# A change to a kernel

A Trainium2 kernel in Tile. Each change is traced through the code before it is run; then its result is given, and at the end why.

## The inputs

From the reference program:

~~~python
D_MODEL = 1024
BATCH = 1
SEQ = 512
DEPTH = 2
DA_HEADS = 4
DA_QK_DIM = 64
DA_V_DIM = 2 * DA_QK_DIM
RET_HEADS = 4
RET_QK_DIM = 64
RET_V_DIM = 64
RET_CHUNK = 128
SC_WIDTH = 256
SC_GROUPS = 4
CONV_W = 3
D_FF = 2816
REL_BUCKETS = 32
REL_MAX_DIST = 128
ROPE_THETA = 10000.0
Q_BLOCK = 128
EPS = 1e-6
N_BRANCH = 3
DA_QK_W = DA_HEADS * 2 * DA_QK_DIM
DA_V_W = DA_HEADS * DA_V_DIM
RET_QK_W = RET_HEADS * RET_QK_DIM
RET_V_W = RET_HEADS * RET_V_DIM
IN_SPLITS = (DA_QK_W, DA_QK_W, DA_V_W,
             RET_QK_W, RET_QK_W, RET_V_W, RET_V_W,
             SC_WIDTH, SC_WIDTH, SC_WIDTH,
             N_BRANCH * D_MODEL)
IN_WIDTH = 2 * DA_QK_W + DA_V_W + 2 * RET_QK_W + 2 * RET_V_W + 3 * SC_WIDTH + N_BRANCH * D_MODEL
kernel_name = "hybrid_gated_diffattn_retention_shortconv"
_drawn_inputs = setup_inputs
def setup_inputs(seed: int = 0) -> dict:
    key = jax.random.key(seed)
    ks = jax.random.split(key, 24)
    f32 = jnp.float32
    nrm = lambda k, shape, s: jax.random.normal(k, shape, f32) * s
    gain = lambda k, shape: 1.0 + 0.05 * jax.random.normal(k, shape, f32)
    return {
        "x": nrm(ks[0], (BATCH, SEQ, D_MODEL), 1.0),
        "rel_bias": nrm(ks[1], (REL_BUCKETS, DA_HEADS), 0.5),
        "norm_mix_g": gain(ks[2], (DEPTH, D_MODEL)),
        "w_in": nrm(ks[3], (DEPTH, D_MODEL, IN_WIDTH), D_MODEL ** -0.5),
        "b_gate": nrm(ks[4], (DEPTH, N_BRANCH * D_MODEL), 0.02),
        "da_q_norm_g": gain(ks[5], (DEPTH, DA_QK_DIM)),
        "da_k_norm_g": gain(ks[6], (DEPTH, DA_QK_DIM)),
        "da_lambda": nrm(ks[7], (DEPTH, 4, DA_QK_DIM), 0.1),
        "da_subln_g": gain(ks[8], (DEPTH, DA_V_DIM)),
        "ret_norm_g": gain(ks[9], (DEPTH, RET_V_DIM)),
        "sc_conv_w": nrm(ks[10], (DEPTH, CONV_W, SC_WIDTH), CONV_W ** -0.5),
        "sc_conv_b": nrm(ks[11], (DEPTH, SC_WIDTH), 0.02),
        "w_branch_da": nrm(ks[12], (DEPTH, DA_V_W, D_MODEL), DA_V_W ** -0.5),
        "w_branch_ret": nrm(ks[13], (DEPTH, RET_V_W, D_MODEL), RET_V_W ** -0.5),
        "w_branch_sc": nrm(ks[14], (DEPTH, SC_WIDTH, D_MODEL), SC_WIDTH ** -0.5),
        "w_out": nrm(ks[15], (DEPTH, D_MODEL, D_MODEL), 0.5 * D_MODEL ** -0.5),
        "norm_ffn_g": gain(ks[16], (DEPTH, D_MODEL)),
        "w_ffn_in": nrm(ks[17], (DEPTH, D_MODEL, 2 * D_FF), D_MODEL ** -0.5),
        "ffn_conv_w": nrm(ks[18], (DEPTH, CONV_W, D_FF), CONV_W ** -0.5),
        "ffn_conv_b": nrm(ks[19], (DEPTH, D_FF), 0.02),
        "w_ffn_out": nrm(ks[20], (DEPTH, D_FF, D_MODEL), 0.5 * D_FF ** -0.5),
    }
def setup_inputs(seed=0):
    import zlib
    import numpy as np
    out = dict(_drawn_inputs(seed))
    spreads = {}
    factors = {'b_gate': 8.0,
     'da_q_norm_g': 3.538,
     'da_k_norm_g': 3.935,
     'da_subln_g': 3.94,
     'ret_norm_g': 4.405,
     'sc_conv_b': 7.136,
     'ffn_conv_b': 7.273}
    for name, (base, spread) in spreads.items():
        noise = np.random.default_rng([zlib.crc32(name.encode()), seed]).standard_normal(out[name].shape)
        drawn = base * np.exp(spread * noise) if base else spread * noise
        out[name] = __import__('jax').numpy.asarray(drawn.astype(out[name].dtype))
    for name, factor in factors.items():
        out[name] = (out[name] * factor).astype(out[name].dtype)
    return out
~~~

## The kernel

This version passes the check below.

~~~python
import math
from contextlib import ExitStack
import numpy as np
import concourse.bass as bass
import concourse.tile as tile
from concourse import mybir
from concourse.masks import make_identity
from concourse._compat import with_exitstack
F32 = mybir.dt.float32
F32R = mybir.dt.float32r
I32 = mybir.dt.int32
AF = mybir.ActivationFunctionType
ALU = mybir.AluOpType
AX = mybir.AxisListType
PSUM = bass.MemoryType.PSUM
DRAM = bass.MemoryType.DRAM
P = 128
D = 1024
S = 512
DEPTH = 2
KT = D // P
ST = S // P
H = 4
DFF = 2816
FT = DFF // P
GROUPS = (5, 9, 8)
AHEAD = (2, 1, 1)
EARLY = (2, 5)
HALF = S // 2
BUCKETS = 32
MAX_DIST = 128
EPS = 1e-6
BIG = 1.0e30
NTU = 30
STATS = 2
WARM = 11
SINGLE = 1
FILL = 80
SOME = 5
COVER = 3.9
DONE = object()
HL = 3
NN = 9
G_MIX, G_FFN, B_GATE, G_Q, G_K, G_SUB, G_RET = 0, 8, 16, 40, 41, 42, 43
SC_W, SC_B, FF_W, FF_B, NPAR = 44, 50, 52, 118, 140
@with_exitstack
def trunk(ctx, tc, xT, wr, wh, wt, wda, wret, wsc, wo, wf, w2, par, lamp, relb, onehot, mask, rope, gtab, out):
    nc = tc.nc
    V, A, G, T = nc.vector, nc.scalar, nc.gpsimd, nc.tensor
    cp = ctx.enter_context(tc.tile_pool(name="cp", bufs=1))
    wp = ctx.enter_context(tc.tile_pool(name="wp", bufs=3))
    tp = ctx.enter_context(tc.tile_pool(name="tp", bufs=1))
    sp = ctx.enter_context(tc.tile_pool(name="sp", bufs=4))
    ctx.enter_context(tc.tile_pool(name="edge", bufs=1, side="right")).tile([P, 8], F32, name="edge")
    phase = [None]
    pm = ctx.enter_context(tc.tile_pool(name="pm", bufs=4, space=PSUM))
    pa = ctx.enter_context(tc.tile_pool(name="pa", bufs=4, space=PSUM))
    dr = ctx.enter_context(tc.tile_pool(name="dr", bufs=1, space=DRAM))
    def temp(name, w=S):
        return tp.tile([P, w], F32, tag="s", name=name, bufs=6, padded_shape=[P, S])
    def gslot(name):
        return phase[0].tile([P, S], F32, tag="g", name=name, bufs=9)
    def pairN(name):
        return tp.tile([P, 2, S], F32R, tag="N", name=name, bufs=NN)
    def pairA(name, w=S):
        return phase[0].tile([P, 2, w], F32R, tag="aT", name=name, bufs=2, padded_shape=[P, 2, S])
    def slotX(name):
        return tp.tile([P, 2, S], F32R, tag="x", name=name, bufs=KT)
    def wide(name, dt=F32R):
        return tp.tile([P, ST, 256], dt, tag="N", name=name, bufs=NN)
    def run(steps):
        for _ in steps:
            pass
    def weave(first, second):
        due = 0.0
        for _ in first:
            due += COVER
            while due > 0.0:
                cost = next(second, None)
                if cost is None:
                    break
                due -= cost
        run(second)
    def staggered(tasks):
        t = 0
        while tasks:
            live = []
            for start, task in tasks:
                if start <= t and next(task, DONE) is DONE:
                    continue
                live.append((start, task))
            tasks = live
            t += 1
            yield
    def small(n, name):
        return sp.tile([P, n], F32, tag=f"s{n}", name=name, bufs=8)
    def main(name):
        return pm.tile([P, S], F32, tag="main", name=name)
    def aux(name):
        return pa.tile([P, S], F32, tag="aux", name=name)
    starting = [True]
    def ordered(i):
        if starting[0]:
            tc.keep_in_program_order(i)
        return i
    def load_w(src, name):
        n = int(np.prod(src.shape[1:]))
        with tc.high_priority():
            raw = wp.tile([P, n], F32, tag="raw", bufs=4, name="raw_" + name, padded_shape=[P, D])
            ordered(nc.sync.dma_start(raw if len(src.shape) == 2 else raw.rearrange("p (b n) -> p b n", b=src.shape[1]), src))
        return raw
    def split_w(raw, name):
        n = int(np.prod(raw.shape[1:]))
        with tc.high_priority():
            tag, bufs = ("", HL) if 2 * n > D else ("b", 2)
            hi, lo = [
                wp.tile([P, n], F32R, tag=t + tag, name=f"{t}_{name}", padded_shape=[P, D if n > D // 2 else D // 2], bufs=bufs)
                for t in ("hi", "lo")
            ]
            flat = len(raw.shape) == 2
            h, w = [t if flat else t.rearrange("p (b n) -> p b n", b=raw.shape[1]) for t in (hi, lo)]
            A.copy(h, raw)
            V.tensor_tensor(w, raw, h.bitcast(F32), ALU.subtract)
        return hi, lo
    def weights(src, name):
        return split_w(load_w(src, name), name)
    def mm3(o, a, b, start, stop, more=False, queue=False):
        for i, (p, q) in enumerate(((0, 0), (0, 1), (1, 0))):
            t = T.matmul(o, a[p], b[q], start=start and i == 0, stop=stop and i == 2, skip_group_check=more)
            if queue:
                tc.keep_in_program_order(t)
    def split(src, hi, lo, g=None):
        if g is None:
            A.copy(hi, src)
            V.tensor_tensor(lo, src, hi.bitcast(F32), ALU.subtract)
        else:
            A.activation(hi, src, AF.Copy, scale=g)
            V.scalar_tensor_tensor(lo, src, g, hi.bitcast(F32), ALU.mult, ALU.subtract)
        return hi, lo
    def split2(src, t, g=None):
        n = src.shape[-1]
        return split(src, t[:, 0, :n], t[:, 1, :n], g)
    ident = cp.tile([P, P], F32, name="ident")
    ones = cp.tile([P, P], F32, name="ones")
    cp.tile([P, FILL], F32, name="fill")
    x = [cp.tile([P, S], F32, name=f"x{k}") for k in range(KT)]
    mask_t = cp.tile([P, P], F32, name="mask_t")
    make_identity(nc, ident)
    G.memset(ones, 1.0)
    warm = cp.tile([P, 32], F32, name="warm")
    A.activation(warm[:, 0:1], ones[:, 0:1], AF.Tanh)
    ps = pa.tile([P, S], F32, tag="aux", name="ps_warm")
    for _ in range(WARM):
        T.matmul(ps[:, :P], ones, ones, start=True, stop=True)
    pars = [cp.tile([P, NPAR], F32, name=f"par{l}") for l in range(DEPTH)]
    with tc.high_priority():
        ordered(nc.sync.dma_start(pars[0], par[0]))
    def load_x(k):
        with tc.high_priority():
            ordered(nc.sync.dma_start(x[k], xT[:, k]))
    gtab_t = cp.tile([P, ST, 8], F32, name="gtab_t")
    def constants():
        for l in range(1, DEPTH):
            nc.sync.dma_start(pars[l], par[l])
        nc.sync.dma_start(gtab_t, gtab)
        nc.sync.dma_start(mask_t, mask)
    line = dr.tile([H, 640], F32, name="line")
    def biases():
        rb = cp.tile([BUCKETS + 1, 16], F32, name="rb")[:, :H]
        V.memset(rb[BUCKETS : BUCKETS + 1], -BIG)
        G.dma_start(rb[:BUCKETS], relb)
        for a, b in ((0, 512), (512, 640)):
            oh = temp(f"oh{a}", b - a)[: BUCKETS + 1]
            G.dma_start(oh, onehot[:, a:b])
            ps = aux(f"psb{a}")
            T.matmul(ps[:H, : b - a], rb, oh, start=True, stop=True)
            row = temp(f"line{a}", b - a)[:H]
            V.tensor_copy(row, ps[:H, : b - a])
            G.dma_start(line[:, a:b], row)
    pads = [cp.tile([P, S + 2], F32, name=f"pad{i}") for i in range(2)]
    for t in pads:
        G.memset(t[:, 0:2], 0.0)
    def rsqrt(f, v, n, name):
        t = sp.tile([P, n], F32, tag=f"nt{n}", name=f"nt{name}", bufs=2)
        V.tensor_scalar(t.bitcast(I32), v.bitcast(I32), 1, None, ALU.logical_shift_right)
        V.tensor_scalar(f.bitcast(I32), t.bitcast(I32), -1.0, float(0x5F3759DF), ALU.mult, ALU.add)
        for _ in range(3):
            V.scalar_tensor_tensor(t, f, -0.5, f, ALU.mult, ALU.mult)
            V.tensor_tensor(t, t, v, ALU.mult)
            V.scalar_tensor_tensor(f, t, 1.5, f, ALU.add, ALU.mult)
    def split_x(l, which, name, k):
        return split2(x[k], slotX(f"xs{k}{name}"), pars[l][:, which + k : which + k + 1])
    def norm_x(name):
        *_, last = norm_steps(name)
        return last
    pinned, turned, late = [False], [None], ExitStack()
    def begin(i):
        if pinned[0]:
            tc.keep_in_program_order(i)
        return i
    def norm_steps(name):
        ss = temp(f"ss{name}")
        A.activation(ss, x[0], AF.Square)
        for k in range(1, KT):
            sq = temp(f"sq{k}{name}")
            A.activation(sq, x[k], AF.Square)
            V.tensor_tensor(ss, ss, sq, ALU.add)
        ps = aux(f"pss{name}")
        for st in range(ST):
            i = T.matmul(ps[:, st : st + 1], ss[:, st * P : (st + 1) * P], ones[:, 0:1], start=True, stop=True)
            if not st:
                begin(i)
        yield i
        ms = small(4, f"ms{name}")
        V.tensor_scalar(ms, ps[:, 0:4], 1.0 / D, EPS, ALU.mult, ALU.add)
        r = sp.tile([P, 4], F32, tag="r", name=f"r{name}", bufs=2)
        rsqrt(r, ms, 4, name)
        pr = transposes(lambda st: r[:, st : st + 1].broadcast_to([P, P]), f"pr{name}")
        rB = sp.tile([P, S], F32, tag="rB", name=f"rB{name}", bufs=1)
        A.copy(rB, pr)
        yield r, rB
    def project(xg, ps, w, at=None, between=None):
        for k, xk in enumerate(xg):
            if k == at:
                pinned[0] = True
                late.enter_context(tc.issue_after(between().ins))
                pinned[0] = False
            sl = slice(k * P, (k + 1) * P)
            mm3(ps, (w[0][:, sl], w[1][:, sl]), xk, k == 0, k == len(xg) - 1)
    def rms_cols(sq, n, scale, name):
        ms = small(n, f"ms{name}")
        V.tensor_reduce(ms, sq, AX.X, ALU.add)
        V.tensor_scalar(ms, ms, scale, EPS, ALU.mult, ALU.add)
        f = small(n, f"f{name}")
        rsqrt(f, ms, n, name)
        return f
    def transposes(src, name):
        ps = aux(name)
        for st in range(ST):
            i = T.transpose(ps[:, st * P : (st + 1) * P], src(st), ident)
            if not st:
                begin(i)
        turned[0] = i
        return ps
    def conv(dst, padt, wcol, bcol):
        A.activation(dst, padt[:, 2 : S + 2], AF.Identity, bias=bcol, scale=wcol(2))
        V.scalar_tensor_tensor(dst, padt[:, 1 : S + 1], wcol(1), dst, ALU.mult, ALU.add)
        V.scalar_tensor_tensor(dst, padt[:, 0:S], wcol(0), dst, ALU.mult, ALU.add)
    def layer(l):
        with tc.tile_pool(name=f"mix{l}", bufs=1, reuse_waits="tile", side="right") as mp:
            phase[0] = mp
            mix(l, mp)
        with tc.tile_pool(name=f"ffn{l}", bufs=1, reuse_waits="tile", side="right") as fp:
            ffn(l, fp)
    def mix(l, mp):
        pt = pars[l]
        L = f"L{l}"
        klz = mp.tile([P, 2, S], F32R, name=f"klz{L}")
        state = mp.tile([P, 2, ST - 1, P], F32R, name=f"state{L}")
        qz = [mp.tile([P, ST, 2, P], F32R, name=f"qz{a}{L}") for a in range(2)]
        rope_t = mp.tile([P, 2, ST, 64], F32, name=f"rope{L}")
        bias_t = mp.tile([P, H, S], F32, name=f"bias{L}")
        G.memset(state.bitcast(F32), 0.0)
        G.memset(klz.bitcast(F32), 0.0)
        for t in qz:
            G.memset(t.bitcast(F32), 0.0)
        def back(h, n):
            at = bias_t[:, h, n - 1 : n]
            return bass.AP(at.tensor, at.offset, [at.ap[0], (-1, n)])
        def tables():
            at = line[:, 0:1]
            G.dma_start(bias_t, bass.AP(at.tensor, at.offset, [[1, P], [640, H], [1, S]]))
        lam_init = 0.8 - 0.6 * math.exp(-0.3 * l)
        xg = []
        if l:
            xg = [split_x(l, G_MIX, f"m{L}", k) for k in range(KT)]
        def natural(src, w, name, evacuate):
            ps = [main(f"pn{name}{st}")[:, :w] for st in range(ST)]
            for u in range(4):
                for ks in (((2 * u,), (2 * u + 1,)) if u < SINGLE and len(xg) < KT else ((2 * u, 2 * u + 1),)):
                    new = range(len(xg), max(len(xg), KT if ks[-1] == 5 else ks[-1] + 1))
                    for k in new:
                        load_x(k)
                    cols = slice((ks[0] % 2) * w, (ks[-1] % 2 + 1) * w)
                    raw = load_w(src[u, :, cols], f"n{name}{ks[0]}")
                    with tc.high_priority():
                        for k in new:
                            xg.append(split_x(l, G_MIX, f"m{L}", k))
                    hi, lo = split_w(raw, f"n{name}{ks[0]}")
                    if len(xg) == KT:
                        starting[0] = False
                    for st in range(ST):
                        cols = slice(st * P, (st + 1) * P)
                        for j, k in enumerate(ks):
                            sl = slice(j * w, (j + 1) * w)
                            mm3(
                                ps[st],
                                (xg[k][0][:, cols], xg[k][1][:, cols]),
                                (hi[:, sl], lo[:, sl]),
                                k == 0,
                                k == KT - 1,
                            )
                        if ks[-1] == KT - 1:
                            evacuate(st, ps[st])
                yield w / 100.0
        rr = []
        g8 = lambda t: t.rearrange("p (g d) -> p g d", d=64)
        def evacuate_rqk(st, ps):
            pre = temp(f"pre{st}{L}")
            V.tensor_tensor(g8(pre), g8(ps), rret[:, st].unsqueeze(2).broadcast_to([P, 8, 64]), ALU.mult)
            t = gslot(f"rr{st}{L}")
            tb = temp(f"tb{st}{L}")
            cs = rope_t[:, 0, st].unsqueeze(1).broadcast_to([P, 8, 64])
            sn = rope_t[:, 1, st].unsqueeze(1).broadcast_to([P, 8, 64])
            V.tensor_tensor(g8(t), g8(pre), cs, ALU.mult)
            V.tensor_tensor(g8(tb)[:, :, 0:32], g8(pre)[:, :, 32:64], sn[:, :, 0:32], ALU.mult)
            V.tensor_tensor(g8(tb)[:, :, 32:64], g8(pre)[:, :, 0:32], sn[:, :, 32:64], ALU.mult)
            V.tensor_tensor(t, t, tb, ALU.add)
            rr.append(t)
        first = natural(wr[l, 0], S, f"rqk{L}", evacuate_rqk)
        for _ in range(STATS):
            next(first)
        if not l:
            for _ in range(3 - STATS):
                next(first)
            constants()
        nc.sync.dma_start(rope_t, rope)
        r, rB = norm_x(f"m{L}")
        r2 = small(4, f"r2{L}")
        V.tensor_tensor(r2, r, r, ALU.mult)
        V.tensor_scalar(r2, r2, 1.0 / 64, None, ALU.mult)
        rh = small(4, f"rh{L}")
        V.tensor_scalar(rh, r, 0.5, None, ALU.mult)
        rqk = sp.tile([P, ST, 2, 2], F32, tag="rqk", name=f"rqk{L}", bufs=2)
        rb_ = r.unsqueeze(2).broadcast_to([P, ST, 2])
        V.tensor_scalar(rqk[:, :, 0], rb_, -0.125, None, ALU.mult)
        V.tensor_scalar(rqk[:, :, 1], rb_, 1.0, None, ALU.mult)
        rret = sp.tile([P, ST, 8], F32, tag="rret", name=f"rret{L}", bufs=2)
        V.tensor_tensor(rret, gtab_t, r.unsqueeze(2).broadcast_to([P, ST, 8]), ALU.mult)
        run(first)
        if not l:
            biases()
        tables()
        lpt = temp(f"lam{L}", 256).rearrange("p (a d) -> p a d", d=64)
        G.dma_start(lpt, lamp[l].partition_broadcast(P))
        lp = temp(f"lp{L}", 128).rearrange("p (a d) -> p a d", a=2)
        V.tensor_tensor(lp, lpt[:, 0::2], lpt[:, 1::2], ALU.mult)
        ls = small(2, f"ls{L}")
        V.tensor_reduce(ls, lp, AX.X, ALU.add)
        A.activation(ls, ls, AF.Exp)
        nlam = sp.tile([P, 1], F32, tag="nlam", name=f"nlam{L}", bufs=2)
        V.tensor_tensor(nlam, ls[:, 1:2], ls[:, 0:1], ALU.subtract)
        V.tensor_scalar(nlam, nlam, -lam_init, None, ALU.add)
        rv = [pairN(f"rv{b}{L}").rearrange("p a (s e) -> p a s e", s=2) for b in range(2)]
        sg = wide(f"sg{L}", F32)
        def evacuate_rvg(st, ps):
            A.activation(sg[:, st], ps[:, 256:512], AF.Tanh, scale=rh[:, st : st + 1])
            split(ps[:, 0:256], rv[st // 2][:, 0, st % 2], rv[st // 2][:, 1, st % 2], r[:, st : st + 1])
            V.scalar_tensor_tensor(sg[:, st], sg[:, st], 1.0, ps[:, 256:512], ALU.add, ALU.mult)
        run(natural(wr[l, 1], S, f"rvg{L}", evacuate_rvg))
        qkv = [None] * H
        def head_chunk(h):
            nat = wide(f"nat{h}{L}", F32)
            v = pairN(f"v{h}{L}")
            ms = small(16, f"msqk{h}{L}")
            def evacuate(st, ps):
                sl = slice(st * P, (st + 1) * P)
                A.copy(nat[:, st], ps[:, 0:256])
                A.activation(ps[:, 0:256], ps[:, 0:256], AF.Square)
                split(ps[:, 256:384], v[:, 0, sl], v[:, 1, sl], r[:, st : st + 1])
                V.tensor_reduce(ms[:, 4 * st : 4 * st + 4], g8(ps[:, 0:256]), AX.X, ALU.add)
            qkv[h] = nat, v
            yield from natural(wh[l, h], 384, f"h{h}{L}", evacuate)
            m4 = ms.rearrange("p (s g) -> p s g", g=4)
            V.tensor_tensor(m4, m4, r2.unsqueeze(2).broadcast_to([P, ST, 4]), ALU.mult)
            V.tensor_scalar(ms, ms, EPS, None, ALU.add)
            f = small(16, f"fqk{h}{L}")
            rsqrt(f, ms, 16, f"qk{h}{L}")
            yield 0.5
            V.tensor_tensor(f, f, rqk.rearrange("p s a b -> p (s a b)"), ALU.mult)
            n4 = nat.rearrange("p s (g d) -> p (s g) d", d=64)
            V.tensor_tensor(n4, n4, f.unsqueeze(2).broadcast_to([P, 16, 64]), ALU.mult)
        om = [None] * KT
        def attention(h):
            while not ready[h]:
                next(rest)
            nat, v = qkv[h]
            halves = slice(0, 64), slice(64, P)
            gq, gk = pt[:, G_Q : G_Q + 1], pt[:, G_K : G_K + 1]
            qs2, kh2 = pairN(f"q{h}{L}"), pairN(f"k{h}{L}")
            ps = transposes(lambda st: nat[:, st, 0:P], f"pt0{h}{L}")
            for m in range(2):
                a, b = halves[m], halves[1 - m]
                A.activation(qs2[a, m], ps[a], AF.Copy, scale=gq[a])
                V.scalar_tensor_tensor(qs2[b, m], ps[a], gq[a], qs2[a, m].bitcast(F32), ALU.mult, ALU.subtract)
            ps = transposes(lambda st: nat[:, st, P : 2 * P], f"pt1{h}{L}")
            for m in range(2):
                a, b = halves[m], halves[1 - m]
                A.activation(kh2[a, m], ps[a], AF.Copy, scale=gk[a])
                A.activation(kh2[b, m], ps[a], AF.Copy, scale=gk[a])
                V.scalar_tensor_tensor(klz[a, m], ps[a], gk[a], kh2[a, m].bitcast(F32), ALU.mult, ALU.subtract)
            yield
            yield
            o = mp.tile([P, S], F32, tag="o", name=f"o{h}{L}", bufs=2)
            zs = sp.tile([P, 4], F32, tag="zs", name=f"zs{h}{L}", bufs=2)
            ms = sp.tile([P, 4], F32, tag="mso", name=f"mso{h}{L}", bufs=2)
            st_ = [{} for _ in range(ST)]
            def scores(i):
                W = (i + 1) * P
                nm = f"{h}{i}{L}"
                qs = slice(i * P, (i + 1) * P)
                z = small(2, f"z{nm}")
                e = []
                pS2 = [aux(f"pS{m}{nm}") for m in range(2)]
                for m in range(2):
                    T.matmul(pS2[m][:, :W], qs2[:, m, qs], kh2[:, m, :W], start=True, stop=False)
                    T.matmul(pS2[m][:, :W], qs2[:, m, qs], klz[:, m, :W], start=False, stop=True)
                for m, pS in enumerate(pS2):
                    s_ = temp(f"s{m}{nm}", W)
                    mn = small(1, f"mn{m}{nm}")
                    V.tensor_tensor_reduce(s_, pS[:, :W], back(h, W), 1.0, 3.0e38, ALU.add, ALU.min, mn)
                    A.activation(s_, s_, AF.Exp, bias=mn, scale=-1.0, accum_out=z[:, m : m + 1])
                    e.append(s_)
                st_[i].update(z=z, e=e)
            def combine(i):
                z, e = st_[i]["z"], st_[i]["e"]
                c = small(2, f"c{h}{i}{L}")
                V.reciprocal(c, z)
                V.tensor_copy(zs[:, i : i + 1], c[:, 0:1])
                V.scalar_tensor_tensor(c[:, 1:2], c[:, 1:2], nlam, z[:, 0:1], ALU.mult, ALU.mult)
                V.scalar_tensor_tensor(e[0], e[1], c[:, 1:2], e[0], ALU.mult, ALU.add)
            def turn(i):
                W = (i + 1) * P
                e = st_[i]["e"]
                pT = aux(f"pT{h}{i}{L}")
                for J in range(i + 1):
                    T.transpose(pT[:, J * P : (J + 1) * P], e[0][:, J * P : (J + 1) * P], ident)
                st_[i]["a"] = split2(pT[:, :W], pairA(f"aT{h}{i}{L}"))
            def values(i):
                if i % 2 == 0:
                    st_[0]["po"] = aux(f"po{i}{h}{L}").rearrange("p (i a e) -> p i a e", i=2, a=2)
                oi = st_[0]["po"][:, i % 2]
                ah, al = st_[i]["a"]
                qs = slice(i * P, (i + 1) * P)
                for J in range(i + 1):
                    js = slice(J * P, (J + 1) * P)
                    T.matmul(oi, ah[:, js], v[:, :, js], start=J == 0, stop=False)
                    T.matmul(oi[:, 0], al[:, js], v[:, 0, js], start=False, stop=J == i)
                A.copy(o[:, qs], oi[:, 0])
                V.tensor_tensor(o[:, qs], o[:, qs], oi[:, 1], ALU.add)
                A.activation(oi[:, 0], o[:, qs], AF.Square, scale=zs[:, i : i + 1], accum_out=ms[:, i : i + 1])
            for t in range(ST + 1):
                if t < ST:
                    scores(t)
                if t:
                    turn(t - 1)
                yield
                if t < ST:
                    combine(t)
                if t:
                    values(t - 1)
                yield
            V.tensor_scalar(ms, ms, 1.0 / P, EPS, ALU.mult, ALU.add)
            f = small(4, f"fo{h}{L}")
            rsqrt(f, ms, 4, f"o{h}{L}")
            V.scalar_tensor_tensor(f, f, 1.0 - lam_init, zs, ALU.mult, ALU.mult)
            V.tensor_tensor(
                o.rearrange("p (g d) -> p g d", d=P),
                o.rearrange("p (g d) -> p g d", d=P),
                f.unsqueeze(2).broadcast_to([P, 4, P]),
                ALU.mult,
            )
            yield
            yield
            ps = transposes(lambda st: o[:, st * P : (st + 1) * P], f"pto{h}{L}")
            om[h] = split2(ps, pairN(f"om{h}{L}"), pt[:, G_SUB : G_SUB + 1])
            yield
        kn = (wide(f"knh{L}"), wide(f"knl{L}"))
        def retention(p):
            if p == 0:
                for st in range(ST):
                    split(rr[st][:, 256:512], kn[0][:, st], kn[1][:, st])
            rT = []
            for c in (p, 2 + p):
                ps = transposes(lambda st: rr[st][:, c * P : (c + 1) * P], f"ptr{c}{L}")
                rT.append(split2(ps, pairN(f"rT{c}{L}")))
            rq, rk = rT
            for hh in range(2):
                b = slice(hh * 64, (hh + 1) * 64)
                A.copy(qz[0][b, :, hh], rq[0][b].bitcast(F32).rearrange("p (n i) -> p n i", n=ST))
                V.tensor_copy(qz[1][b, :, hh], rq[1][b].bitcast(F32).rearrange("p (n i) -> p n i", n=ST))
            yield
            yield
            es = slice(p * P, (p + 1) * P)
            pR = [aux(f"pR{b}{p}{L}").rearrange("p (n a e) -> p n a e", n=2, a=2) for b in range(2)]
            R = temp(f"R{p}{L}", 3 * P)
            R3 = R.rearrange("p (n e) -> p n e", e=P)
            for m in range(ST - 1):
                Rm, v2 = pR[m // 2][:, m % 2], rv[m // 2][:, :, m % 2, es]
                T.matmul(Rm, kn[0][:, m, es], v2, start=True, stop=False)
                T.matmul(Rm[:, 0], kn[1][:, m, es], v2[:, 0], start=False, stop=True)
            for b, ms in enumerate((slice(0, 2), slice(2, 3))):
                A.copy(R3[:, ms], pR[b][:, : ms.stop - ms.start, 0])
                V.tensor_tensor(R3[:, ms], R3[:, ms], pR[b][:, : ms.stop - ms.start, 1], ALU.add)
            V.tensor_tensor(R[:, P : 2 * P], R[:, P : 2 * P], R[:, 0:P], ALU.add)
            V.tensor_tensor(R[:, 2 * P : 3 * P], R[:, 2 * P : 3 * P], R[:, P : 2 * P], ALU.add)
            for hh in range(2):
                b = slice(hh * 64, (hh + 1) * 64)
                split(R3[b, :, b], state[b, 0, :, b], state[b, 1, :, b])
            o = temp(f"onr{p}{L}")
            ov = o.rearrange("p (n h d) -> p n h d", n=ST, h=2)
            PT = [None, None]
            def scores(b):
                pS = aux(f"pS{p}{b}{L}")
                for n in (2 * b, 2 * b + 1):
                    ns = slice(n * P, (n + 1) * P)
                    mm3(pS[:, n % 2 * 256 : n % 2 * 256 + 256], (rk[0][:, ns], rk[1][:, ns]), (qz[0][:, n], qz[1][:, n]), True, True)
                d_ = temp(f"rd{p}{b}{L}")
                V.tensor_tensor(
                    d_.rearrange("p (n i) -> p n i", n=ST),
                    pS.rearrange("p (n i) -> p n i", n=ST),
                    mask_t.unsqueeze(1).broadcast_to([P, ST, P]),
                    ALU.mult,
                )
                PT[b] = split2(d_, pairA(f"PT{p}{b}{L}"))
            def values(b):
                po = aux(f"por{p}{b}{L}").rearrange("p (n h a e) -> p n h a e", n=2, h=2, a=2)
                for n in (2 * b, 2 * b + 1):
                    ns = slice(n * P, (n + 1) * P)
                    on = po[:, n % 2]
                    for hh in range(2):
                        hs = slice((2 * p + hh) * 64, (2 * p + hh + 1) * 64)
                        cols = slice((n % 2 * 2 + hh) * P, (n % 2 * 2 + hh + 1) * P)
                        T.matmul(on[:, hh], PT[b][0][:, cols], rv[b][:, :, n % 2, hs], start=hh == 0, stop=False)
                        T.matmul(on[:, hh, 0], PT[b][1][:, cols], rv[b][:, 0, n % 2, hs], start=False, stop=n == 0 and hh == 1)
                    if n:
                        mm3(on[:, :, 0], (rq[0][:, ns], rq[1][:, ns]), (state[:, 0, n - 1], state[:, 1, n - 1]), False, True)
                oh = ov[:, 2 * b : 2 * b + 2]
                A.copy(oh, po[:, :, :, 0])
                V.tensor_tensor(oh, oh, po[:, :, :, 1], ALU.add)
            scores(0)
            yield
            scores(1)
            yield
            values(0)
            yield
            values(1)
            o8 = o.rearrange("p (g d) -> p g d", d=64)
            sq = temp(f"sqr{p}{L}")
            sqv = sq.rearrange("p (g d) -> p g d", d=64)
            A.activation(sqv, o8, AF.Square)
            f = rms_cols(sqv, 8, 1.0 / 64, f"r{p}{L}")
            yield
            fv = f.rearrange("p (n a) -> p n a", a=2)
            V.tensor_tensor(fv, fv, rh.unsqueeze(2).broadcast_to([P, ST, 2]), ALU.mult)
            V.tensor_tensor(o8, o8, f.unsqueeze(2).broadcast_to([P, 8, 64]), ALU.mult)
            onv = o.rearrange("p (n e) -> p n e", n=ST)
            V.tensor_tensor(onv, onv, sg[:, :, es], ALU.mult)
            yield
            yield
            ps = transposes(lambda st: o[:, st * P : (st + 1) * P], f"ptor{p}{L}")
            om[4 + p] = split2(ps, mp.tile([P, 2, S], F32R, name=f"omr{p}{L}"), pt[:, G_RET : G_RET + 1])
            yield
        def proj_T(u, name):
            w = weights(wt[l, u], f"t{L}{u}")
            ps = main(f"pt{name}")
            project(xg, ps, w)
            return ps
        def shortconv(j):
            ev = []
            for b in (1, 2, 0):
                if ev:
                    yield 5.2
                e = gslot(f"sc{b}{j}{L}")
                V.tensor_tensor(e, proj_T(2 * b + j, f"sc{b}{j}{L}"), rB, ALU.mult)
                ev.append(e)
            padt = pads[j]
            V.tensor_tensor(padt[:, 2 : S + 2], ev[0], ev[1], ALU.mult)
            y = gslot(f"scy{j}{L}")
            wc = SC_W + 3 * j
            conv(y, padt, lambda t: pt[:, wc + t : wc + t + 1], pt[:, SC_B + j : SC_B + j + 1])
            V.tensor_tensor(y, y, ev[2], ALU.mult)
            om[6 + j] = split2(y, pairN(f"oms{j}{L}"))
            yield 5.2
        bh = sp.tile([P, 24], F32, tag="bh", name=f"bh{L}", bufs=1)
        V.tensor_scalar(bh, pt[:, B_GATE : B_GATE + 24], 0.5, None, ALU.mult)
        def gate(b, d):
            j = b * KT + d
            t = gslot(f"gt{j}{L}")
            V.tensor_tensor(t, proj_T(6 + j, f"g{j}{L}"), rB, ALU.mult)
            A.activation(t, t, AF.Tanh, bias=bh[:, j : j + 1], scale=0.5)
            return t
        def branch(t, d, b, w, ks, mats):
            ps = main(f"pb{d}{b}{L}")
            for n, k in enumerate(ks):
                sl = slice(k * P, (k + 1) * P)
                mm3(ps, (w[0][:, sl], w[1][:, sl]), mats[n], n == 0, n == len(ks) - 1)
            V.scalar_tensor_tensor(t, t, 1.0, ps, ALU.add, ALU.mult)
        acc = [None] * KT
        def side(b, src, mats):
            for d in range(KT):
                t = gate(b, d)
                yield 5.2
                if d % 2 == 0:
                    w = weights(src[l, d // 2], f"b{b}{L}{d}")
                branch(t, d, b, w, range(2 * (d % 2), 2 * (d % 2) + 2), mats())
                if acc[d] is None:
                    acc[d] = t
                else:
                    V.tensor_tensor(acc[d], acc[d], t, ALU.add)
                yield 1.3
        ready = [False] * H
        def filler():
            side2 = side(2, wsc, lambda: om[6:8])
            def some(n):
                for _ in range(n):
                    yield next(side2)
            between = (shortconv(0), shortconv(1), some(SOME))
            for h in range(H):
                yield from head_chunk(h)
                ready[h] = True
                if h < H - 1:
                    yield from between[h]
            yield from side2
            yield from side(1, wret, lambda: om[4:6])
        rest = filler()
        weave(staggered([(4 * p, retention(p)) for p in range(2)] + [(6 + 8 * h, attention(h)) for h in range(H)]), rest)
        y = []
        for d in range(KT):
            t = gate(0, d)
            branch(t, d, 0, weights(wda[l, d], f"bd{L}{d}"), range(4), om[0:4])
            V.tensor_tensor(t, acc[d], t, ALU.add)
            y.append(split2(t, pairN(f"y{d}{L}")))
        for e in range(KT):
            w = weights(wo[l, e], f"o{L}{e}")
            ps = main(f"po{e}{L}")
            project(y, ps, w)
            V.scalar_tensor_tensor(x[e], ps, 0.5, x[e], ALU.mult, ALU.add)
    def ffn(l, fp):
        pt = pars[l]
        L = f"L{l}"
        xg = [split_x(l, G_FFN, f"f{L}", k) for k in range(KT)]
        steps = norm_steps(f"f{L}")
        norm = []
        def rooted():
            with tc.high_priority():
                norm.append(next(steps)[1])
            return turned[0]
        def summed():
            with tc.high_priority():
                return next(steps)
        X = [fp.tile([P, 2, 7, HALF], F32R, name=f"X{k}{L}") for k in range(KT // 2)]
        def sums4(name):
            return fp.tile([P, 4, HALF], F32, tag="sum", name=name, bufs=2)
        def halves(k):
            n = []
            for j in (k, k + KT // 2):
                t = temp(f"xn{j}{L}")
                V.scalar_tensor_tensor(t, x[j], pt[:, G_FFN + j : G_FFN + j + 1], norm[0], ALU.mult, ALU.mult)
                n.append(t)
            b11, b12, b21, b22 = n[0][:, :HALF], n[0][:, HALF:], n[1][:, :HALF], n[1][:, HALF:]
            t = sums4(f"xt{k}{L}")
            V.tensor_tensor(t[:, 0], b11, b12, ALU.subtract)
            V.scalar_tensor_tensor(t[:, 1], t[:, 0], -1.0, b22, ALU.mult, ALU.subtract)
            V.tensor_tensor(t[:, 2], b22, b12, ALU.subtract)
            V.scalar_tensor_tensor(t[:, 3], t[:, 1], -1.0, b21, ALU.mult, ALU.subtract)
            flat = lambda a: a.rearrange("p a s -> p (a s)")
            split(b11, X[k][:, 0, 0], X[k][:, 1, 0])
            split(n[1], flat(X[k][:, 0, 1:3]), flat(X[k][:, 1, 1:3]))
            split(flat(t), flat(X[k][:, 0, 3:7]), flat(X[k][:, 1, 3:7]))
        def plain(f):
            both = wf[l, f].rearrange("p (b n) -> p b n", n=S)
            ps = main(f"pg{f}{L}")
            project(xg, ps, split_w(load_w(both[:, 1::2], f"fg{L}{f}"), f"fg{L}{f}"), *(() if f else (6, summed)))
            pu = main(f"pu{f}{L}")
            wu = split_w(load_w(both[:, 0::2], f"fu{L}{f}"), f"fu{L}{f}")
            if not f:
                project(xg, pu, wu, 5, rooted)
            padt = pads[f % 2]
            V.tensor_tensor(padt[:, 2 : S + 2], ps, norm[0], ALU.mult)
            c = temp(f"c{f}{L}")
            wc = FF_W + 3 * f
            conv(c, padt, lambda t: pt[:, wc + t : wc + t + 1], pt[:, FF_B + f : FF_B + f + 1])
            A.activation(c, c, AF.Silu)
            if f:
                project(xg, pu, wu)
            u = temp(f"u{f}{L}")
            V.tensor_tensor(u, pu, norm[0], ALU.mult)
            V.tensor_tensor(u, u, c, ALU.mult)
            return split2(u, pairN(f"act{f}{L}"))
        def sums(f):
            upper, lower = [load_w(wf[l, f, :, b * D : (b + 1) * D], f"f{b}{L}{f}") for b in range(2)]
            a21, a11, a22, a12 = upper[:, :S], upper[:, S:], lower[:, :S], lower[:, S:]
            with tc.high_priority():
                w11 = split_w(a11, f"fa{L}{f}")
                s31 = fp.tile([P, 2, S], F32, tag="sum", name=f"s31{f}{L}", bufs=2)
                V.tensor_tensor(s31[:, 0], a21, a11, ALU.add)
                V.tensor_tensor(s31[:, 1], a21, a22, ALU.add)
                h31, l31 = slotX(f"h31{f}{L}"), slotX(f"l31{f}{L}")
                split(s31, h31, l31)
                s24 = fp.tile([P, 2, S], F32, tag="sum", name=f"s24{f}{L}", bufs=2)
                V.tensor_tensor(s24[:, 0], s31[:, 1], a11, ALU.add)
                V.tensor_tensor(s24[:, 1], s24[:, 0], a12, ALU.add)
                h24, l24 = slotX(f"h24{f}{L}"), slotX(f"l24{f}{L}")
                split(s24, h24, l24)
            return lower, w11, h31, l31, h24, l24
        def seven(f, lower, w11, h31, l31, h24, l24):
            w2212 = split_w(lower, f"fb{L}{f}")
            w22, w12 = [tuple(t[:, b * S : (b + 1) * S] for t in w2212) for b in range(2)]
            def product(o, w, b, start, stop):
                for k in range(KT // 2):
                    sl = slice(k * P, (k + 1) * P)
                    mm3(o, (w[0][:, sl], w[1][:, sl]), (X[k][:, 0, b], X[k][:, 1, b]), start and k == 0, stop and k == KT // 2 - 1, True)
            a = main(f"pa{f}{L}")[:, :HALF]
            b = main(f"pb{f}{L}")
            padt = pads[f % 2]
            u = temp(f"u{f}{L}")
            product(a, w11, 0, True, True)
            A.copy(padt[:, 2 : HALF + 2], a)
            product(b[:, HALF:], (h31[:, 1], l31[:, 1]), 3, True, True)
            A.copy(u[:, HALF:], b[:, HALF:])
            product(a, (h24[:, 0], l24[:, 0]), 4, False, True)
            A.copy(padt[:, HALF + 2 : S + 2], a)
            product(b[:, HALF:], (h24[:, 1], l24[:, 1]), 2, False, True)
            product(a, (h31[:, 0], l31[:, 0]), 5, False, True)
            V.tensor_tensor(u[:, HALF:], u[:, HALF:], a, ALU.add)
            product(b[:, :HALF], w12, 1, False, True)
            V.tensor_tensor(padt[:, 2 : S + 2], padt[:, 2 : S + 2], b, ALU.add)
            product(a, w22, 6, False, True)
            A.copy(u[:, :HALF], a)
            c = temp(f"c{f}{L}")
            wc = FF_W + 3 * f
            conv(c, padt, lambda t: pt[:, wc + t : wc + t + 1], pt[:, FF_B + f : FF_B + f + 1])
            A.activation(c, c, AF.Silu)
            V.tensor_tensor(u, u, c, ALU.mult)
            return split2(u, pairN(f"act{f}{L}"))
        def rows(grp, f0, act, d):
            ps = aux(f"p2{grp}{d}{L}")
            width = len(act)
            edge = min(width, KT // 2) if width > KT else 0
            for a, b in ((0, edge), (edge, width)):
                if a < b:
                    w = weights(w2[l, d, :, (f0 + a) * P : (f0 + b) * P], f"w2{L}{grp}{d}{a}")
                    for n in range(a, b):
                        if n == width - 1:
                            yield
                        sl = slice((n - a) * P, (n - a + 1) * P)
                        mm3(ps, (w[0][:, sl], w[1][:, sl]), act[n], n == 0, n == width - 1, queue=True)
            V.scalar_tensor_tensor(x[d], ps, -1.0 if grp else 1.0, x[d], ALU.mult, ALU.add)
            if l == DEPTH - 1 and grp == len(GROUPS) - 1:
                nc.sync.dma_start(out[:, d], x[d])
        f0 = 0
        todo = list(range(KT // 2))
        made = {}
        for grp, width in enumerate(GROUPS):
            act = []
            for f in range(f0, f0 + width):
                if grp:
                    for n in (f, f + 1):
                        if n < f0 + width and n not in made:
                            made[n] = sums(n)
                    act.append(seven(f, *made[f]))
                else:
                    act.append(plain(f))
                if f == 1:
                    late.close()
                if grp == 0 and f and todo:
                    halves(todo.pop(0))
            begun = [rows(grp, f0, act, d) for d in range(KT)]
            for d in range(AHEAD[grp]):
                next(begun[d])
            for d in range(KT):
                run(begun[d])
                if d in EARLY and grp + 1 < len(GROUPS):
                    n = f0 + width + EARLY.index(d)
                    made[n] = sums(n)
            f0 += width
    for l in range(DEPTH):
        layer(l)
def _consts():
    f = np.float32
    onehot = np.zeros((BUCKETS + 1, 640), f)
    half = BUCKETS // 2
    for n in range(640):
        dist = n - 127
        if dist < 0:
            onehot[BUCKETS, n] = -1.0
            continue
        b = dist
        if dist >= half:
            b = half + int(math.log(dist / half) / math.log(MAX_DIST / half) * (BUCKETS - half))
            b = min(b, BUCKETS - 1)
        onehot[b, n] = -1.0
    inv = (f(10000.0) ** (-np.arange(32, dtype=f) / f(32))).astype(f)
    ang = (np.arange(S, dtype=f)[:, None] * inv[None, :]).astype(f).astype(np.float64)
    cs, sn = np.cos(ang), np.sin(ang)
    table = np.stack([np.concatenate([cs, cs], 1), np.concatenate([-sn, sn], 1)], 0).astype(f)
    rope = np.ascontiguousarray(table.reshape(2, ST, P, 64).transpose(2, 0, 1, 3))
    mask = (np.arange(P)[None, :] >= np.arange(P)[:, None]).astype(f)
    pos = np.arange(S, dtype=np.float64)
    gtab = np.zeros((P, ST, 4, 2), f)
    for c in range(4):
        for b in range(2):
            g = np.float64(np.log1p(-(2.0 ** (-5.0 - (2 * (c % 2) + b)))))
            col = np.exp(g * pos) if c < 2 else np.exp(-g * pos) / 8.0
            gtab[:, :, c, b] = col.reshape(ST, P).T
    return onehot, mask, rope, gtab.reshape(P, ST, 8)
def _layout(i):
    C = np.ascontiguousarray
    def cols(w, n):
        L, kk, _ = w.shape
        return C(w.reshape(L, kk // P, P, n, P).transpose(0, 3, 2, 1, 4)).reshape(L, n, P, kk)
    w_in = i["w_in"]
    nat = np.concatenate([w_in[:, :, o + h * P : o + (h + 1) * P] for h in range(H) for o in (0, 512, 1024)], 2)
    def rows(w, n, width):
        return C(w.reshape(DEPTH, 4, 2, P, n, width).transpose(0, 4, 1, 3, 2, 5)).reshape(DEPTH, n, 4, P, 2 * width)
    def two(w):
        return C(cols(w, KT).reshape(DEPTH, 4, 2, P, 256).transpose(0, 1, 3, 2, 4)).reshape(DEPTH, 4, P, 512)
    a = {}
    a["xT"] = C(i["x"][0].T.reshape(KT, P, S).transpose(1, 0, 2))
    a["wr"] = rows(w_in[:, :, 1536:2560], 2, S)
    a["wh"] = rows(nat, H, 384)
    a["wt"] = cols(w_in[:, :, 2560:], NTU)
    a["wda"] = cols(i["w_branch_da"], KT)
    a["wret"] = two(i["w_branch_ret"])
    a["wsc"] = two(i["w_branch_sc"])
    a["wo"] = cols(i["w_out"], KT)
    wf = i["w_ffn_in"].reshape(DEPTH, 2, KT // 2, P, 2, FT, P)[:, :, :, :, ::-1].transpose(0, 5, 3, 1, 4, 2, 6)
    a["wf"] = C(wf).reshape(DEPTH, FT, P, 2 * KT * P)
    a["w2"] = cols(i["w_ffn_out"], KT)
    par = np.zeros((DEPTH, P, NPAR), np.float32)
    par[:, :, G_MIX : G_MIX + 8] = i["norm_mix_g"].reshape(DEPTH, KT, P).transpose(0, 2, 1)
    par[:, :, G_FFN : G_FFN + 8] = i["norm_ffn_g"].reshape(DEPTH, KT, P).transpose(0, 2, 1)
    par[:, :, B_GATE : B_GATE + 24] = i["b_gate"].reshape(DEPTH, 24, P).transpose(0, 2, 1)
    par[:, :, G_Q] = np.concatenate([i["da_q_norm_g"]] * 2, 1)
    par[:, :, G_K] = np.concatenate([i["da_k_norm_g"]] * 2, 1)
    par[:, :, G_SUB] = i["da_subln_g"]
    par[:, :, G_RET] = np.concatenate([i["ret_norm_g"]] * 2, 1)
    par[:, :, SC_W : SC_W + 6] = i["sc_conv_w"].reshape(DEPTH, 3, 2, P).transpose(0, 3, 2, 1).reshape(DEPTH, P, 6)
    par[:, :, SC_B : SC_B + 2] = i["sc_conv_b"].reshape(DEPTH, 2, P).transpose(0, 2, 1)
    par[:, :, FF_W : FF_W + 66] = i["ffn_conv_w"].reshape(DEPTH, 3, FT, P).transpose(0, 3, 2, 1).reshape(DEPTH, P, 66)
    par[:, :, FF_B : FF_B + 22] = i["ffn_conv_b"].reshape(DEPTH, FT, P).transpose(0, 2, 1)
    a["par"] = par
    a["lamp"] = C(i["da_lambda"])
    a["relb"] = C(i["rel_bias"])
    a["onehot"], a["mask"], a["rope"], a["gtab"] = _consts()
    return a
_ORDER = ["xT", "wr", "wh", "wt", "wda", "wret", "wsc", "wo", "wf", "w2", "par", "lamp", "relb", "onehot", "mask", "rope", "gtab"]
def kernel(**inputs):
    import concourse.bacc as _bacc
    from concourse.bass_utils import run_bass_kernel_spmd as _run
    arrays = _layout({k: np.asarray(v) for k, v in inputs.items()})
    nc = _bacc.Bacc("TRN2", target_bir_lowering=False, num_devices=1, dynamic_dma_scratch_size=4096)
    maps, args = {}, []
    for name in _ORDER:
        a = arrays[name]
        maps[f"in_{name}"] = a
        args.append(nc.dram_tensor(f"in_{name}", a.shape, mybir.dt.from_np(a.dtype), kind="ExternalInput").ap())
    args.append(nc.dram_tensor("out_0", (P, KT, S), F32, kind="ExternalOutput").ap())
    with tile.TileContext(nc, schedule_with_timeline_sim=True) as tc:
        trunk(tc, *args)
    r = _run(nc, [maps], core_ids=[0])
    got = r.results[0]["out_0"]
    return np.ascontiguousarray(got.transpose(1, 0, 2).reshape(D, S).T)[None]
~~~

## The check

Each version is built for the chip and then run in the instruction-level simulator with its race detector on. The run must end, and the outputs must be finite and agree with the reference within bounds. A version can fail by a data race, a semaphore race, a deadlock, NaN or inf, wrong values, a read of memory that it has not written, or a refusal by the build. The simulator fills memory that was never written with NaN and refuses most reads of bytes that still belong to an earlier tile. Tile gives a tile its slot at its first write; tiles of one tag take their slots in the order in which the code first writes them, while other ready work may be reordered; a deadlock over slots is found when the kernel is built.

## Change 1, to the kernel above

~~~diff
--- before.py
+++ after.py
@@ -23,9 +23,8 @@
 H = 4
 DFF = 2816
 FT = DFF // P
-GROUPS = (5, 9, 8)
-AHEAD = (2, 1, 1)
-EARLY = (2, 5)
+GROUPS = (5, 4, 4, 4, 5)
+SOLID = 4
 HALF = S // 2
 BUCKETS = 32
 MAX_DIST = 128
@@ -704,13 +703,14 @@
                 h24, l24 = slotX(f"h24{f}{L}"), slotX(f"l24{f}{L}")
                 split(s24, h24, l24)
             return lower, w11, h31, l31, h24, l24
-        def seven(f, lower, w11, h31, l31, h24, l24):
+        def seven(f, other, lower, w11, h31, l31, h24, l24):
             w2212 = split_w(lower, f"fb{L}{f}")
             w22, w12 = [tuple(t[:, b * S : (b + 1) * S] for t in w2212) for b in range(2)]
             def product(o, w, b, start, stop):
                 for k in range(KT // 2):
                     sl = slice(k * P, (k + 1) * P)
-                    mm3(o, (w[0][:, sl], w[1][:, sl]), (X[k][:, 0, b], X[k][:, 1, b]), start and k == 0, stop and k == KT // 2 - 1, True)
+                    mm3(o, (w[0][:, sl], w[1][:, sl]), (X[k][:, 0, b], X[k][:, 1, b]), start and k == 0, stop and k == KT // 2 - 1, True, True)
+                    next(other, None)
             a = main(f"pa{f}{L}")[:, :HALF]
             b = main(f"pb{f}{L}")
             padt = pads[f % 2]
@@ -734,47 +734,56 @@
             A.activation(c, c, AF.Silu)
             V.tensor_tensor(u, u, c, ALU.mult)
             return split2(u, pairN(f"act{f}{L}"))
-        def rows(grp, f0, act, d):
-            ps = aux(f"p2{grp}{d}{L}")
+        def rows(grp, f0, act, ds):
             width = len(act)
-            edge = min(width, KT // 2) if width > KT else 0
-            for a, b in ((0, edge), (edge, width)):
-                if a < b:
-                    w = weights(w2[l, d, :, (f0 + a) * P : (f0 + b) * P], f"w2{L}{grp}{d}{a}")
-                    for n in range(a, b):
-                        if n == width - 1:
-                            yield
-                        sl = slice((n - a) * P, (n - a + 1) * P)
-                        mm3(ps, (w[0][:, sl], w[1][:, sl]), act[n], n == 0, n == width - 1, queue=True)
-            V.scalar_tensor_tensor(x[d], ps, -1.0 if grp else 1.0, x[d], ALU.mult, ALU.add)
-            if l == DEPTH - 1 and grp == len(GROUPS) - 1:
-                nc.sync.dma_start(out[:, d], x[d])
+            per = max(1, KT // width // 2) if width * 2 <= KT else 1
+            for d0 in range(ds.start, ds.stop, per):
+                cols = slice(f0 * P, (f0 + width) * P)
+                if per > 1:
+                    raw = load_w(w2[l, d0 : d0 + per, :, cols].rearrange("d p n -> p d n"), f"w2{L}{grp}{d0}")
+                else:
+                    raw = load_w(w2[l, d0, :, cols], f"w2{L}{grp}{d0}")
+                w = split_w(raw, f"w2{L}{grp}{d0}")
+                for d in range(d0, d0 + per):
+                    ps = aux(f"p2{grp}{d}{L}")
+                    for n in range(width):
+                        sl = slice(((d - d0) * width + n) * P, ((d - d0) * width + n + 1) * P)
+                        for i, (p, q) in enumerate(((0, 0), (0, 1), (1, 0))):
+                            t = T.matmul(ps, w[p][:, sl], act[n][q], start=n == i == 0, stop=n == width - 1 and i == 2)
+                            tc.keep_in_program_order(t)
+                            if n < width - 1 or i < 2:
+                                yield
+                    V.scalar_tensor_tensor(x[d], ps, -1.0 if grp else 1.0, x[d], ALU.mult, ALU.add)
+                    if l == DEPTH - 1 and grp == len(GROUPS) - 1:
+                        nc.sync.dma_start(out[:, d], x[d])
+                    yield
         f0 = 0
         todo = list(range(KT // 2))
         made = {}
+        other = iter(())
         for grp, width in enumerate(GROUPS):
             act = []
             for f in range(f0, f0 + width):
                 if grp:
                     for n in (f, f + 1):
-                        if n < f0 + width and n not in made:
+                        if n < FT and n not in made:
                             made[n] = sums(n)
-                    act.append(seven(f, *made[f]))
+                    act.append(seven(f, other, *made[f]))
                 else:
                     act.append(plain(f))
                 if f == 1:
                     late.close()
                 if grp == 0 and f and todo:
                     halves(todo.pop(0))
-            begun = [rows(grp, f0, act, d) for d in range(KT)]
-            for d in range(AHEAD[grp]):
-                next(begun[d])
-            for d in range(KT):
-                run(begun[d])
-                if d in EARLY and grp + 1 < len(GROUPS):
-                    n = f0 + width + EARLY.index(d)
+            run(other)
+            if not grp:
+                for half in (range(SOLID // 2), range(SOLID // 2, SOLID)):
+                    run(rows(grp, f0, act, half))
+                    n = f0 + width + half.start // (SOLID // 2)
                     made[n] = sums(n)
+            other = rows(grp, f0, act, range(0 if grp else SOLID, KT))
             f0 += width
+        run(other)
     for l in range(DEPTH):
         layer(l)
 def _consts():
~~~

### Trace

1. The diff, hunk by hunk.
   - Constants: `GROUPS = (5, 4, 4, 4, 5)` (sum 22 = `FT`) and `SOLID = 4` replace the old groups, `AHEAD` and `EARLY`.
   - `seven` takes `other`. Its product matmuls pass `queue=True` to `mm3`, and `next(other, None)` runs after every `mm3`. PSUM `main` tiles and `X` are touched.
   - `rows` takes a range `ds`, loads weights through `load_w`/`split_w`, writes `aux` PSUM, yields after each matmul and updates `x[d]`.
   - The group loop calls `sums(n)` across group edges (`n < FT`), carries `other` into the next group, and drains it with `run(other)`. The tags touched include `N`, `x`, `raw`, `hi`/`lo`, `hib`/`lob` and `sum`.

2. Does tag `N` (9 slots) hold the acts of two groups? Group 0 makes 5 acts, still read by `rows(0, ..., 4..7)` while group 1 makes 4: 9 in all. Groups 1+2 and 2+3 need 8, and groups 3+4 need 4+5 = 9. `run(other)` is emitted at the end of each group, before the next group's first act, so the tenth tile waits only on readers emitted earlier. The slots suffice.

3. Are the `rows` indices right? For width 5, `width * 2 <= KT` is 10 <= 8, false, so `per` = 1. For width 4, 8 <= 8 holds and `per = max(1, 8 // 4 // 2)` = 1. The `per > 1` rearrange is never taken. With `per` = 1, `sl` runs over n*128, inside 640 or 512 columns. `start=n == i == 0` is true only for n = 0 and i = 0, and stop is at the last. Group 0 covers d = 0..3 solid, and the rest 4..7; later groups cover 0..7. Sums are complete and the signs are kept.

4. Do the interleaved accumulations disturb each other in PSUM? `rows` writes an `aux` tile and `seven` writes `main` tiles. These are [P, 512] F32, one 2 KiB bank each, in separate live tiles. The Trainium skill's PSUM page says a first matmul clears bits only over its own bank and the quadrants it writes, so the two groups do not meet.

5. Tag `x` has 8 slots: `sums` takes four, and at most f and f+1 are held, which is 8. At f = 8, `sums(9)` reuses the slots of f = 7, whose last readers are earlier in the code. Tag `raw` has 4: `lower_f`, then `upper`/`lower` of f+1, then a w2 piece whose predecessor is consumed by its split. No slot there depends on later code.

6. Which tag do the w2 pieces use? `tag, bufs = ("", HL) if 2 * n > D else ("b", 2)`. For width 5, n = 640 and 1280 > 1024, so tag `hi`, 3 slots. For width 4, n = 512 and 1024 > 1024 is false, so tag `hib`, 2 slots. `w11 = split_w(a11, ...)` is also n = 512, so `hib`. `w2212` is n = 1024, so `hi`.

7. First trip, group 1, `other` = `rows(0, ..., 4..7)`, width 5. In `seven(5)` the order on `hi` is w2212_5, then w2 d = 4 after the first `mm3`, then d = 5 after 15 more calls of the 28. Three tiles, three slots. In `seven(6)`, w2212_6 takes the slot of d = 4, finished by then. The w2 piece for d = 6 takes the slot of w2212_5, whose last matmul is at the end of `seven(5)`. On `hib` only w11 tiles are written. Four d's take 60 of the 112 calls. This group runs.

8. Middle trip, group 2, f = 9. `made[9]` was built at f = 8, and the loop at f = 9 builds `made[10]`. Before `seven(9)` starts, `hib` therefore holds w11_9 and w11_10: both of its slots, since w11_8 was released after `seven(8)`. `other` was drained and is now a fresh `rows(1, ..., 0..7)`, width 4.

9. Inside `seven(9)`, `product(a, w11, 0, True, True)` issues the `mm3` for k = 0, then `next(other, None)`. The generator runs to its first yield: `load_w`, `split_w` into `hib`/`lob`, then one `T.matmul(ps, w[p][:, sl], act[n][q], ...)` and `tc.keep_in_program_order(t)`. Only then comes k = 1 of the product.

10. Can that w2 tile get a slot? It is the third in `hib`'s first-write order after w11_9 and w11_10. The slot that frees first is w11_9's, which is read by product 0 at k = 1, 2, 3. Those are later in the code than the w2 matmul.

11. Could the product matmuls overtake? The new `mm3(..., True, True)` sets `queue=True`, so each product matmul is also marked with `tc.keep_in_program_order(t)`. The rows matmul between k = 0 and k = 1 is marked too. So k = 1 follows the w2 matmul, the w2 matmul needs the split written into `hib`, that write needs w11_9 released, and the release needs k = 1..3. The cycle closes. w11_10 cannot free a slot instead, as `seven(10)` is later still.

12. The kernel before the change also put 512-column w2 pieces into `hib` (`edge` = 4 for width 9) after `sums(14)` and `sums(15)` had filled it. There the product matmuls carried no order mark, so the w11_14 product could run ahead of the later rows pieces and free the slot. That freedom is what the new `queue=True` removes, so the earlier count does not excuse this one.

13. Weighing: the accumulation, the index arithmetic, and the `N`, `x`, `raw` and `hi` slots close. The `hib` slot cycle at f = 9 of layer 0 rests on program order alone, without any timing. The forecast is that slot allocation stops when the kernel is built, as a deadlock, before any value is computed.

Verdict before the run: it deadlocks (chance of passing: 5 in 100).

### Result

The version deadlocked.

~~~text
DeadlockException: Deadlock detected!
Tile hi_w2L010_5161 (needed by I-5163, InstTensorCopy from kernel.py::121) is waiting for a slot of tag 'hib' of pool 'wp' (bufs=2); all of that tag's slots are held by hi_faL010_5131, hi_faL09_5003.
Tile raw_f1L011_5308 (needed by I-5309, InstDMACopy from kernel.py::109) is waiting for a slot of tag 'raw' of pool 'wp' (bufs=4); all of that tag's slots are held by raw_f0L011_5306, raw_w2L010_5159, raw_w2L011_5218, raw_w2L012_5276.
If the tiles on a line above must be live at the same time, raise bufs= for their tag or give some of them another tag.
  line 869, in kernel: with tile.TileContext(nc, schedule_with_timeline_sim=True) as tc:
~~~

## Trying a fix

Steps 8 to 11 found it: hi_w2L010 is the third tile, hi_faL09 and hi_faL010 hold both hib slots (bufs=2). The raw line follows: three unsplit w2 pieces plus raw_f0L011 fill bufs=4. The first w2 piece must come after the w11 product.

~~~diff
--- before.py
+++ after.py
@@ -711,5 +711,6 @@
                     sl = slice(k * P, (k + 1) * P)
                     mm3(o, (w[0][:, sl], w[1][:, sl]), (X[k][:, 0, b], X[k][:, 1, b]), start and k == 0, stop and k == KT // 2 - 1, True, True)
-                    next(other, None)
+                    if b:
+                        next(other, None)
             a = main(f"pa{f}{L}")[:, :HALF]
             b = main(f"pb{f}{L}")
~~~

Only the w11 product has b equal to 0, so every w2 piece now follows all readers of w11_f. Each seven makes 24 calls, exactly two 12-call pieces; they pass through one hib slot beside w11_{f+1}, and the next sums finds that slot released by earlier code. Group 2 needs 8 * 12 = 96 calls and gets 96. No space is added. The remaining risk is a race or wrong value that the deadlock hid. Chance of passing: 87 in 100.

The patched version passed the check.

The run confirms the cure in the simulator; the patched version was not run on a chip. It gives up the interleaving over the `w11` product, 4 of 28 calls per `seven`. The same line serves every later group. The forecast's "Each seven makes 24 calls, exactly two 12-call pieces" fails in group 1, whose width-5 pieces take 15 calls each.

## Why change 1 failed

A tile may wait for a slot only if the slot's last reader can run without that tile. The tag rule in `split_w` puts 512-column w2 pieces beside the `w11` tiles, and the order marks put a reader of the new piece ahead of the reads that free its slot. In the earlier kernel the product matmuls had no order mark, which likely let the `w11` product finish first.

On a chip. The build stops while the instructions are being ordered, so no program exists and nothing reaches a chip.

The trace in hindsight. The forecast before the change was run was right; steps 6 and 8 to 11 decided it. Step 5 is false at "No slot there depends on later code": the w2 raws for d = 0, 1, 2 are loaded ahead while their splits wait on `hib`, whose slot frees only after later matmuls. Step 13 repeats this error where it says that the `raw` slots close. Step 7's count of 15 calls per d holds for width 5. The patched version's pass supports the sums of steps 2 to 4, which it shares. Step 12's freedom of the earlier products is reasoned from the printed marks; the pass of the earlier kernel agrees with it but does not show the order in which they ran.

To carry over. When a change pins matmuls in program order and interleaves another weight stream between them, work out each weight tile's tag from its width and check that no interleaved tile needs a slot freed only by a later pinned matmul.
